# A change to a kernel

A Trainium2 kernel in Tile for eight cores. Each change is traced through the code before it is run; then its result is given, and at the end why.

## The inputs

From the reference program:

~~~python
D_MODEL = 1024
BATCH = 1
SEQ = 256
DEPTH = 2
HEAD_DIM = 64
D_MIX = D_MODEL
N_HEADS_TOTAL = D_MIX // HEAD_DIM
N_HEADS_DIL = N_HEADS_TOTAL // 2
N_LRU_BLOCKS = N_HEADS_TOTAL // 4
N_HEADS_SB = N_HEADS_TOTAL // 4
W_DIL = N_HEADS_DIL * HEAD_DIM
W_LRU = N_LRU_BLOCKS * HEAD_DIM
W_SB = N_HEADS_SB * HEAD_DIM
D_IN = 4 * W_DIL + 2 * W_LRU + 4 * W_SB
ROPE_DIM = HEAD_DIM // 4
ROPE_THETA = 500000.0
DILATED_PATTERNS = ((128, 1), (512, 4), (2048, 16))
CONV_WIDTH = 4
LRU_C = 8.0
Q_BLOCK = 128
EPS = 1e-6
kernel_name = 'hybrid_dilated_rglru_stickbreaking'
_drawn_inputs = setup_float32
def setup_float32(seed: int = 0) -> dict:
    key = jax.random.key(0)
    ks = jax.random.split(key, 13)
    f32 = jnp.float32
    x = jax.random.normal(ks[0], (BATCH, SEQ, D_MODEL), f32)
    norm_gain = 1.0 + 0.02 * jax.random.normal(ks[1], (DEPTH, D_MODEL), f32)
    w_in = jax.random.normal(ks[2], (DEPTH, D_MODEL, D_IN), f32) * D_MODEL ** -0.5
    conv_w = jax.random.normal(ks[3], (DEPTH, CONV_WIDTH, W_LRU), f32) * CONV_WIDTH ** -0.5
    conv_b = 0.01 * jax.random.normal(ks[4], (DEPTH, W_LRU), f32)
    gate_a_w = jax.random.normal(ks[5], (DEPTH, N_LRU_BLOCKS, HEAD_DIM, HEAD_DIM), f32) * HEAD_DIM ** -0.5
    gate_a_b = 0.01 * jax.random.normal(ks[6], (DEPTH, N_LRU_BLOCKS, HEAD_DIM), f32)
    gate_x_w = jax.random.normal(ks[7], (DEPTH, N_LRU_BLOCKS, HEAD_DIM, HEAD_DIM), f32) * HEAD_DIM ** -0.5
    gate_x_b = 0.01 * jax.random.normal(ks[8], (DEPTH, N_LRU_BLOCKS, HEAD_DIM), f32)
    u = jax.random.uniform(ks[9], (DEPTH, W_LRU), f32, minval=0.9, maxval=0.999)
    a0 = u ** (1.0 / LRU_C)
    lru_lambda = jnp.log(a0) - jnp.log1p(-a0)
    w_out = jax.random.normal(ks[10], (DEPTH, D_MIX, D_MODEL), f32) * D_MIX ** -0.5
    final_gain = 1.0 + 0.02 * jax.random.normal(ks[11], (D_MODEL,), f32)
    return {'x': x, 'norm_gain': norm_gain, 'w_in': w_in, 'conv_w': conv_w, 'conv_b': conv_b,
            'gate_a_w': gate_a_w, 'gate_a_b': gate_a_b, 'gate_x_w': gate_x_w, 'gate_x_b': gate_x_b,
            'lru_lambda': lru_lambda, 'w_out': w_out, 'final_gain': final_gain}
def setup_float32(seed=0):
    import zlib
    import numpy as np
    out = dict(_drawn_inputs(seed))
    spreads = {}
    factors = {'norm_gain': 4.688,
     'conv_b': 3.54,
     'gate_a_b': 29.979,
     'gate_x_b': 26.581,
     'final_gain': 8.008}
    for name, (base, spread) in spreads.items():
        noise = np.random.default_rng([zlib.crc32(name.encode()), seed]).standard_normal(out[name].shape)
        drawn = base * np.exp(spread * noise) if base else spread * noise
        out[name] = __import__('jax').numpy.asarray(drawn.astype(out[name].dtype))
    for name, factor in factors.items():
        out[name] = (out[name] * factor).astype(out[name].dtype)
    return out
def setup_inputs():
    return {k: jnp.asarray(v).astype(jnp.bfloat16) for k, v in setup_float32(0).items()}
~~~

## The kernel

This version passes the check below.

~~~python
import numpy as np
import ml_dtypes
from concourse import mybir
import concourse.bass as bass
BF = mybir.dt.bfloat16
F32 = mybir.dt.float32
HF = mybir.dt.float16
AF = mybir.ActivationFunctionType
ALU = mybir.AluOpType
AX = mybir.AxisListType
ET = mybir.EngineType
NEG = -30000.0
EPS = 1e-6
LOW = -43.0
A0, B0, L0, G0, V0, NC = 0, 128, 256, 384, 512, 608
CORES = ("core_a", "core_b", "hbm")
PAIR = ("core_a", "core_b")
GROUPS = [list(range(8))]
def input_shard_spec():
    return {
        "w_out": (None, None, CORES),
        "conv_w": (None, None, PAIR),
        "conv_b": (None, PAIR),
        "gate_a_w": (None, PAIR, None, "hbm"),
        "gate_a_b": (None, PAIR, "hbm"),
        "gate_x_w": (None, PAIR, None, "hbm"),
        "gate_x_b": (None, PAIR, "hbm"),
        "lru_lambda": (None, CORES),
        "final_gain": (CORES,),
    }
def _tables():
    bf = ml_dtypes.bfloat16
    q = np.arange(128)[:, None]
    k = np.arange(128)[None, :]
    def logc(delta):
        c = ((delta >= 0) & (delta <= 128)).astype(np.float64)
        c += (delta >= 0) & (delta % 4 == 0)
        c += (delta >= 0) & (delta % 16 == 0)
        v = np.where(c > 0, np.log(np.maximum(c, 1)), NEG)
        return v
    cb = np.stack([logc(q - k), logc(128 + q - k), logc(q - k)], axis=1).astype(np.float16)
    pos = np.arange(256, dtype=np.float64)
    inv = 500000.0 ** (-np.arange(0, 16, 2, dtype=np.float64) / 16)
    ang = inv[:, None] * pos[None, :]
    s = 8.0 ** -0.5
    c16 = np.concatenate([np.cos(ang), np.cos(ang)], 0) * s
    s16 = np.concatenate([-np.sin(ang), np.sin(ang)], 0) * s
    rope = np.concatenate([c16, s16], 0).astype(np.float32)
    sel = np.zeros((8, 64, 32))
    for r in range(8):
        for j in range(32):
            sel[r, (r % 2) * 32 + j, j] = 1.0
    return cb, rope, sel.astype(bf)
def flat(ap):
    return ap.rearrange("p a b -> p (a b)")
def kernel(tc, ins, outs):
    nc = tc.nc
    out = outs[0]
    x_d, w_d, wo_d = ins["x"], ins["w_in"], ins["w_out"]
    cb_np, rope_np, sel_np = _tables()
    cb_d = nc.inline_tensor(cb_np, name="cb")
    rope_d = nc.inline_tensor(rope_np, name="rope")
    sel_d = nc.inline_tensor(sel_np, name="sel")
    V, S, P, T = nc.vector, nc.scalar, nc.gpsimd, nc.tensor
    with tc.sbuf_pool(name="sb", bufs=1) as sb, tc.psum_pool(name="ps", bufs=1) as ps, \
            nc.allow_non_contiguous_dma(reason="small parameter loads"), \
            tc.manual_schedule(engines={ET.PE, ET.Activation, ET.DVE, ET.SP, ET.Pool}):
        def tl(shape, dt, name):
            return sb.tile(shape, dt, name=name)
        def pt(shape, tag, dt=F32):
            return ps.tile(shape, dt, tag=tag, name=tag)
        xn = tl([128, 2, 1024], BF, "xn")
        ng = tl([8, 128], BF, "ng")
        gw = tl([64, 2, 96], BF, "gw")
        gbr = tl([1, 2, 64], BF, "gbr")
        cw = tl([64, 2, 4], BF, "cw")
        cvb = tl([64, 2], BF, "cvb")
        lam = tl([32, 2], BF, "lam")
        nc.sync.dma_start(out=xn[:, 0, :], in_=x_d[0, 0:128, :])
        nc.scalar.dma_start(out=xn[:, 1, :], in_=x_d[0, 128:256, :])
        nc.scalar.dma_start(out=ng[:], in_=ins["norm_gain"][0, :].rearrange("(k p) -> k p", p=128))
        S.preload_act_table_set("natural_log_exp_and_others")
        pid = nc.sync.partition_id()
        pair = pid >> 1
        w = [tl([128, 8, NC], BF, f"w{l}") for l in range(2)]
        wo = [tl([128, 8, 128], BF, f"wo{l}") for l in range(2)]
        def wload(l, c0, n, src):
            nc.sync.dma_start(
                out=w[l][:, :, c0:c0 + n],
                in_=w_d[l].rearrange("(k p) e -> p k e", p=128)[:, :, bass.ds(src, n)])
        def wload_qk(l):
            wload(l, A0, 64, pid * 64)
            wload(l, B0, 64, pid * 64 + 512)
        def wload_gates(l):
            wload(l, G0, 64, pid * 64 + 1536)
            wload(l, G0 + 64, 32, pid * 32 + 2304)
            wload(l, G0 + 96, 32, pid * 32 + 3328)
        def wload_v(l):
            wload(l, V0 + 64, 32, pid * 32 + 3072)
            wload(l, V0, 64, pid * 64 + 1024)
        def wload_x(l):
            wload(l, L0, 64, pair * 64 + 2048)
        def wload_qs(l):
            wload(l, A0 + 64, 64, pair * 64 + 2560)
        def wload_ks(l):
            wload(l, B0 + 64, 64, pair * 64 + 2816)
        def woload(l):
            nc.sync.dma_start(out=wo[l][0:64, :, :], in_=wo_d[l, 0:512, :].rearrange("(r p) e -> p r e", p=64))
            nc.sync.dma_start(out=wo[l][64:96, :, :], in_=wo_d[l, 512:768, :].rearrange("(r p) e -> p r e", p=32))
            nc.sync.dma_start(out=wo[l][96:128, :, :], in_=wo_d[l, 768:1024, :].rearrange("(r p) e -> p r e", p=32))
        xs_nat = tl([128, 2, 128], BF, "xs_nat")
        hgb = tl([128, 1], BF, "hgb")
        wload_qk(0)
        nc.sync.dma_start(out=gw[:, 0, 64:96], in_=sel_d[bass.ds(pid, 1), :, :].rearrange("a i o -> i (a o)"))
        wload_x(0)
        wload_qs(0)
        wload_ks(0)
        wload_gates(0)
        wload_v(0)
        nc.sync.dma_start(out=xs_nat[:], in_=x_d[0].rearrange("(t p) d -> p t d", p=128)[:, :, bass.ds(pid * 128, 128)])
        nc.sync.dma_start(out=hgb[:], in_=ins["norm_gain"][1, bass.ds(pid * 128, 128)].rearrange("(p a) -> p a", a=1))
        woload(0)
        wload_x(1)
        wload_qk(1)
        wload_qs(1)
        wload_gates(1)
        def prep_rot(l, c):
            dst = L0 + (64 if c == A0 else 96)
            P.tensor_copy(w[l][:, :, dst:dst + 8], w[l][:, :, c + 8:c + 16])
            P.tensor_copy(w[l][:, :, dst + 8:dst + 16], w[l][:, :, c:c + 8])
        zer = tl([128, 256], HF, "zer")
        V.memset(zer[:], 0.0)
        for l in range(2):
            V.memset(w[l][:, :, L0 + 80:L0 + 96], 0.0)
            V.memset(w[l][:, :, L0 + 112:L0 + 128], 0.0)
        gen = tl([128, 8, 128], HF, "gen")
        V.memset(gen[:, 0, :], 0.0)
        P.affine_select(out=gen[:, 0, :], in_=gen[:, 0, :], pattern=[[-1, 128]], base=0, channel_multiplier=1, compare_op=ALU.not_equal, fill=1.0)
        rope = tl([128, 2, 256], F32, "rope")
        V.memset(rope[:, 0, :], 8.0 ** -0.5)
        V.memset(rope[:, 1, :], 0.0)
        P.dma_start(out=gw[:, :, 0:32], in_=ins["gate_a_w"][:, 0, :, :].rearrange("l i o -> i l o"))
        P.dma_start(out=gw[:, :, 32:64], in_=ins["gate_x_w"][:, 0, :, :].rearrange("l i o -> i l o"))
        P.dma_start(out=cw[:], in_=ins["conv_w"][:, :, :].rearrange("l w c -> c l w"))
        P.dma_start(out=rope[0:16, 0, :], in_=rope_d[0:16, :])
        P.dma_start(out=rope[64:80, 1, :], in_=rope_d[16:32, :])
        P.dma_start(out=lam[:], in_=ins["lru_lambda"][:, :].rearrange("l c -> c l"))
        P.dma_start(out=cvb[:], in_=ins["conv_b"][:, :].rearrange("l c -> c l"))
        prep_rot(0, A0)
        P.dma_start(out=gbr[:, :, 0:32], in_=ins["gate_a_b"][:, 0, :].unsqueeze(0))
        P.dma_start(out=gbr[:, :, 32:64], in_=ins["gate_x_b"][:, 0, :].unsqueeze(0))
        prep_rot(0, B0)
        cb = tl([128, 3, 128], HF, "cbt")
        P.dma_start(out=cb[:], in_=cb_d[:, :, :])
        V.memset(gen[:, 1:4, :], 0.0)
        for i in (1, 3):
            P.affine_select(out=gen[:, i, :], in_=gen[:, i, :], pattern=[[1, 128]], base=0, channel_multiplier=-1, compare_op=ALU.is_gt, fill=NEG)
        V.memset(gen[:, 4, :], -1.0)
        P.affine_select(out=gen[:, 4, :], in_=gen[:, 4, :], pattern=[[-1, 128]], base=0, channel_multiplier=1, compare_op=ALU.is_ge, fill=0.0)
        V.memset(gen[:, 5, :], -1.0)
        V.memset(gen[:, 6:8, :], 0.0)
        shc = flat(gen[:, 6:8, :])
        P.affine_select(out=shc, in_=shc, pattern=[[-1, 256]], base=1, channel_multiplier=1, compare_op=ALU.not_equal, fill=1.0)
        ident, zmask, tri, mones = gen[:, 0, :], gen[:, 1:4, :], gen[:, 4, :], gen[:, 5, :]
        fg = tl([128, 128], BF, "fg")
        P.dma_start(out=fg[:], in_=ins["final_gain"][:].partition_broadcast(128))
        onesr = tl([128, 128], HF, "onesr")
        V.memset(onesr[:], 1.0)
        onec = tl([128, 1], BF, "onec")
        V.memset(onec[:], 1.0 / 1024)
        epst = tl([128, 1], F32, "epst")
        V.memset(epst[:], EPS)
        xl = [tl([65, 259], HF, f"xl{l}") for l in range(2)]
        wc = [tl([65, 4, 96], BF, f"wc{l}") for l in range(2)]
        for l in range(2):
            V.memset(xl[l][0:64, 0:3], 0.0)
            V.memset(xl[l][64:65, :], 1.0)
            V.memset(wc[l][64:65, :, :], 0.0)
        dmy = pt([128, 256], "D")
        def dummy(n):
            for _ in range(n):
                T.matmul(dmy[:], zer[:, 0:128], zer[:], start=True, stop=True)
        def prep_conv(l, eng):
            if l == 1:
                eng.tensor_copy(gw[:, 1, 64:96], gw[:, 0, 64:96])
            for j in range(4):
                eng.tensor_scalar(wc[l][0:64, j, :], gw[:, l, :], cwf[:, l, j:j + 1], None, ALU.mult)
        dummy(18)
        cwf = tl([64, 2, 4], F32, "cwf")
        hgain = tl([128, 1], F32, "hgain")
        lamf = tl([32, 2], F32, "lamf")
        le = tl([32, 2], F32, "le")
        lsl = tl([32, 2], F32, "lsl")
        ss = tl([128, 3], F32, "ss")
        junk = tl([128, 1024], BF, "junk")
        junk2 = tl([128, 1024], BF, "junk2")
        S.activation(junk[:], xn[:, 0, :], AF.Square, accum_out=ss[:, 0:1])
        V.scalar_tensor_tensor(junk2[:, 0:512], xn[:, 1, 0:512], 1.0, xn[:, 1, 0:512], ALU.mult, ALU.mult, accum_out=ss[:, 1:2])
        S.activation(junk2[:, 512:1024], xn[:, 1, 512:1024], AF.Square, accum_out=ss[:, 2:3])
        V.tensor_tensor(ss[:, 1:2], ss[:, 1:2], ss[:, 2:3], ALU.add)
        rs = tl([128, 2], F32, "rs")
        dr = tl([128, 2, 128], HF, "dr")
        S.activation(rs[:], ss[:, 0:2], AF.Ln, scale=1.0 / 1024, bias=epst[:])
        S.activation(rs[:], rs[:], AF.Exp, scale=-0.5)
        ngp = pt([128, 8], "m")
        ngT = tl([128, 8], F32, "ngT")
        T.matmul(ngp[:], ng[:], gen[0:8, 0, 0:8], start=True, stop=True)
        V.tensor_copy(ngT[:], ngp[:])
        for t in range(2):
            V.tensor_scalar(dr[:, t, :], ident, rs[:, t:t + 1], None, ALU.mult)
        V.tensor_copy(cwf[:], cw[:])
        dummy(2)
        hT = tl([128, 8, 256], HF, "hT")
        def trans(k):
            tp = pt([128, 256], ("tp1", "Z", "B", "A", "m", "G")[k % 6])
            for t in range(2):
                T.matmul(tp[:, t * 128:(t + 1) * 128], xn[:, t, k * 128:(k + 1) * 128], dr[:, t, :], start=(t == 0), stop=(t == 1))
            if k % 2 == 0:
                V.tensor_scalar(hT[:, k, :], tp[:], ngT[:, k:k + 1], None, ALU.mult)
            else:
                S.mul(hT[:, k, :], tp[:], ngT[:, k:k + 1])
        def prep_bias(l):
            bp = pt([1, 96], "m")
            T.matmul(bp[:], cvb[:, l:l + 1], gw[:, l, :], start=True, stop=True)
            V.tensor_tensor(wc[l][64:65, 3, 0:64], bp[:, 0:64], gbr[:, l, :], ALU.add)
            V.tensor_copy(wc[l][64:65, 3, 64:96], bp[:, 64:96])
        prep_conv(1, P)
        prep_rot(1, A0)
        prep_rot(1, B0)
        yall = [tl([128, 8, 256], HF, f"yall{l}") for l in range(2)]
        hall = tl([128, 8, 256], BF, "hall")
        hg = tl([128, 256], BF, "hg")
        sqo = tl([128, 256], BF, "sqo")
        ssp = tl([128, 2], F32, "ssp")
        ssall = tl([128, 8, 2], F32, "ssall")
        hown = tl([128, 256], BF, "hown")
        for l in range(2):
            W = w[l]
            h = hT if l == 0 else hall
            def mm(p, c0, n, k):
                T.matmul(p, W[:, k, c0:c0 + n], h[:, k, :], start=(k == 0), stop=(k == 7))
            def projT(tag, c0, n):
                p = pt([128, 256], tag)
                for k in range(8):
                    mm(p[0:n, :], c0, n, k)
                return p
            gs = tl([128, 256], F32, f"gs{l}")
            eg = tl([128, 256], F32, f"eg{l}")
            sg = tl([128, 256], F32, f"sg{l}")
            eri = tl([64, 256], F32, f"eri{l}")
            Cr, Sr, rbc, rtok = rope[:, 0, :], rope[:, 1, :], None, None
            if l == 0:
                pL = pt([128, 256], "L")
                for k in range(8):
                    trans(k)
                    if k >= 6:
                        mm(pL[:], L0, 128, k - 6)
                for k in range(2, 8):
                    mm(pL[:], L0, 128, k)
                prep_conv(0, V)
                S.copy(xl[l][0:64, 3:259], pL[0:64, :])
                prep_bias(0)
                V.tensor_copy(rope[96:112, 1, :], rope[64:80, 1, :])
                V.tensor_copy(lamf[:], lam[:])
                S.activation(le[:], lamf[:], AF.Abs)
                S.activation(le[:], le[:], AF.Exp, scale=-1.0)
                S.activation(le[:], le[:], AF.Ln, bias=1.0)
                V.tensor_scalar(lamf[:], lamf[:], 0.0, 8.0, ALU.min, ALU.mult)
                V.scalar_tensor_tensor(lsl[:], le[:], -8.0, lamf[:], ALU.mult, ALU.add)
            else:
                ssr = tl([128, 2], F32, "ssr")
                V.tensor_reduce(ssr[:], ssall[:].rearrange("p r t -> p t r"), AX.X, ALU.add)
                rtok = tl([128, 2], F32, "rtok")
                S.activation(rtok[:], ssr[:], AF.Ln, bias=epst[:])
                S.activation(rtok[:], rtok[:], AF.Exp, scale=-0.5)
                dr2 = tl([128, 2, 128], HF, "dr2")
                rp = pt([128, 256], "Z")
                pL = pt([128, 256], "L")
                for k in range(3):
                    mm(pL[:], L0, 128, k)
                for t in range(2):
                    V.tensor_scalar(dr2[:, t, :], ident, rtok[:, t:t + 1], None, ALU.mult)
                    T.matmul(rp[:, t * 128:(t + 1) * 128], onesr[:], dr2[:, t, :], start=(t == 0), stop=(t == 1))
                for k in range(3, 8):
                    mm(pL[:], L0, 128, k)
                pG = pt([128, 256], "G")
                for k in range(4):
                    mm(pG[:], G0, 128, k)
                rbc = tl([128, 256], F32, "rbc")
                S.copy(rbc[:], rp[:])
                crt = tl([128, 2, 256], F32, "crt")
                V.tensor_tensor(xl[l][0:64, 3:259], pL[0:64, :], rbc[0:64, :], ALU.mult)
                P.tensor_tensor(crt[:, 1, :], rope[:, 1, :], rbc[:], ALU.mult)
                Cr, Sr = crt[:, 0, :], crt[:, 1, :]
            def gates_in():
                if l == 0:
                    S.copy(gs[:], pG[:])
                else:
                    V.tensor_tensor(gs[:], pG[:], rbc[:], ALU.mult)
                V.tensor_scalar(eg[:], gs[:], LOW, None, ALU.max)
                S.activation(eg[:], eg[:], AF.Exp, scale=-1.0)
            qT = tl([128, 256], HF, f"qT{l}")
            kT = tl([128, 256], HF, f"kT{l}")
            if l == 0:
                pA = projT("A", A0, 128)
            pg = pt([96, 256], "m")
            for j in range(4):
                T.matmul(pg[:], wc[l][:, j, :], xl[l][:, j:j + 256], start=(j == 0), stop=(j == 3))
            V.tensor_scalar(eri[:], pg[0:64, :], LOW, None, ALU.max)
            S.activation(eri[:], eri[:], AF.Exp, scale=-1.0)
            S.activation(eri[:], eri[:], AF.Ln, bias=1.0)
            S.activation(eri[:], eri[:], AF.Exp, scale=-1.0)
            if l == 1:
                for k in range(4, 8):
                    mm(pG[:], G0, 128, k)
                gates_in()
                V.tensor_tensor(crt[:, 0, :], rope[:, 0, :], rbc[:], ALU.mult)
                pA = projT("A", A0, 128)
            V.tensor_tensor(qT[:], pA[:], Cr, ALU.mult)
            pB = projT("B", B0, 128)
            if l == 0:
                pG = projT("G", G0, 128)
            pR = pL
            la = tl([128, 4, 256], F32, f"la{l}")
            a, ix, m, hl = (la[64:96, i, :] for i in range(4))
            S.activation(a, eri[0:32, :], AF.Exp, scale=lsl[:, l:l + 1])
            P.tensor_tensor(m, a, a, ALU.mult)
            if l == 1:
                S.activation(eg[:], eg[:], AF.Ln, bias=1.0)
                S.activation(eg[:], eg[:], AF.Exp, scale=-1.0)
                P.tensor_tensor(sg[:], gs[:], eg[:], ALU.mult)
            tqk = tl([32, 2, 256], HF, f"tqk{l}")
            V.tensor_tensor(tqk[:, 0, :], pR[64:96, :], Sr[64:96, :], ALU.mult)
            V.tensor_tensor(tqk[:, 1, :], pR[96:128, :], Sr[96:128, :], ALU.mult)
            V.tensor_tensor(qT[0:32, :], qT[0:32, :], tqk[:, 0, :], ALU.add)
            V.tensor_tensor(ix, pg[64:96, :], eri[32:64, :], ALU.mult)
            V.tensor_tensor(kT[:], pB[:], Cr, ALU.mult)
            V.tensor_tensor(kT[0:32, :], kT[0:32, :], tqk[:, 1, :], ALU.add)
            pZ = pt([128, 3, 128], "Z")
            T.matmul(flat(pZ[:]), ident, flat(zmask), start=True, stop=False)
            pS = pt([128, 3, 128], "A")
            T.matmul(flat(pS[:]), ident, flat(cb[:]), start=True, stop=False)
            pW = pt([128, 3, 128], "L")
            T.matmul(flat(pW[:]), ident, flat(zmask), start=True, stop=False)
            T.matmul(flat(pZ[:, 0:2, :]), kT[64:128, 0:128], qT[64:128, :], start=False, stop=False)
            T.matmul(pZ[:, 2, :], kT[64:128, 128:256], qT[64:128, 128:256], start=False, stop=True)
            T.matmul(pS[:, 0, :], qT[0:64, 0:128], kT[0:64, 0:128], start=False, stop=False)
            T.matmul(flat(pS[:, 1:3, :]), qT[0:64, 128:256], kT[0:64, :], start=False, stop=True)
            ez = tl([128, 3, 128], F32, f"ez{l}")
            V.tensor_scalar(ez[:], pZ[:], -LOW, None, ALU.min)
            S.activation(ez[:], ez[:], AF.Exp)
            S.activation(ez[:], ez[:], AF.Ln, bias=1.0)
            S.activation(m, m, AF.Ln, scale=-0.9999999, bias=1.0)
            nm = tl([128, 2], F32, f"nm{l}")
            V.tensor_reduce(nm[:, 0:1], pS[:, 0, :], AX.X, ALU.max, negate=True)
            V.tensor_reduce(nm[:, 1:2], flat(pS[:, 1:3, :]), AX.X, ALU.max, negate=True)
            pe = tl([128, 3, 128], HF, f"pe{l}")
            sm = tl([128, 2], F32, f"sm{l}")
            S.activation(pe[:, 0, :], pS[:, 0, :], AF.Exp, bias=nm[:, 0:1], accum_out=sm[:, 0:1])
            S.activation(flat(pe[:, 1:3, :]), flat(pS[:, 1:3, :]), AF.Exp, bias=nm[:, 1:2], accum_out=sm[:, 1:2])
            S.activation(m, m, AF.Exp, scale=0.5)
            P.tensor_tensor(ix, ix, m, ALU.mult)
            pv = pt([128, 2, 96], "tp1")
            for t in range(2):
                for k in range(8):
                    T.matmul(pv[:, t, :], h[:, k, t * 128:(t + 1) * 128], W[:, k, V0:V0 + 96], start=(k == 0), stop=(k == 7))
            dummy(4)
            sp = tl([128, 3, 128], HF, f"sp{l}")
            V.scalar_tensor_tensor(sp[:], pZ[:], 30000.0, ez[:], ALU.min, ALU.max)
            v = tl([128, 2, 96], HF, f"v{l}")
            if l == 0:
                V.tensor_copy(v[:], pv[:])
            else:
                for t in range(2):
                    V.tensor_scalar(v[:, t, :], pv[:, t, :], rtok[:, t:t + 1], None, ALU.mult)
            T.matmul(flat(pW[:]), tri, flat(sp[:]), start=False, stop=False)
            T.matmul(pW[:, 1, :], mones, sp[:, 2, :], start=False, stop=True)
            dummy(2)
            stick = tl([128, 3, 128], HF, f"stick{l}")
            S.activation(stick[:], pW[:], AF.Exp)
            if l == 0:
                gates_in()
                S.activation(eg[:], eg[:], AF.Ln, bias=1.0)
            rsm = tl([128, 2], F32, f"rsm{l}")
            dg = tl([128, 2, 128], HF, f"dg{l}")
            V.reciprocal(rsm[:], sm[:])
            for t in range(2):
                V.tensor_scalar(dg[:, t, :], ident, rsm[:, t:t + 1], None, ALU.mult)
            pPT = pt([128, 3, 128], "B")
            pT = tl([128, 3, 128], HF, f"pT{l}")
            for b in range(3):
                T.matmul(pPT[:, b, :], pe[:, b, :], dg[:, min(b, 1), :], start=True, stop=True)
            dummy(1)
            S.copy(pT[:], pPT[:])
            if l == 0:
                S.activation(eg[:], eg[:], AF.Exp, scale=-1.0)
                P.tensor_tensor(sg[:], gs[:], eg[:], ALU.mult)
            pd = pt([128, 2, 32], "tp1")
            T.matmul(pd[:, 0, :], shc[:, 0:128], v[:, 0, 64:96], start=True, stop=False)
            T.matmul(pd[:, 1, :], shc[:, 128:256], v[:, 0, 64:96], start=False, stop=False)
            T.matmul(pd[:, 1, :], shc[:, 0:128], v[:, 1, 64:96], start=False, stop=True)
            dv = tl([128, 2, 32], HF, f"dv{l}")
            V.tensor_tensor(dv[:], pd[:], v[:, :, 64:96], ALU.subtract)
            y = tl([128, 256], HF, f"y{l}")
            V.tensor_tensor_scan(hl, a, ix, 0.0, ALU.mult, ALU.add)
            P.tensor_tensor(y[64:96, :], hl, sg[64:96, :], ALU.mult)
            dummy(2)
            py = pt([64, 256], "B")
            T.matmul(py[:], v[:, 0, 0:64], flat(pT[:, 0:2, :]), start=True, stop=False)
            T.matmul(py[:, 128:256], v[:, 1, 0:64], pT[:, 2, :], start=False, stop=True)
            pys = pt([32, 256], "Z")
            T.matmul(pys[:], v[:, 0, 64:96], shc, start=True, stop=False)
            T.matmul(pys[:, 128:256], v[:, 1, 64:96], shc[:, 0:128], start=False, stop=False)
            T.matmul(pys[:], dv[:, 0, :], flat(stick[:, 0:2, :]), start=False, stop=False)
            T.matmul(pys[:, 128:256], dv[:, 1, :], stick[:, 2, :], start=False, stop=True)
            V.tensor_tensor(y[0:64, :], py[:], sg[0:64, :], ALU.mult)
            V.tensor_tensor(y[96:128, :], pys[:], sg[96:128, :], ALU.mult)
            Y = yall[l]
            pieces, groups = ((64, 96), (0, 64), (96, 128)), ((0, 96), (96, 128))
            with tc.collective(replica_groups=GROUPS, shared_outs=[Y[:]], sems=3) as cc:
                incs = [cc.remote_dma_broadcast_einops(Y[p0:p1], y[p0:p1, :], remote_sem=cc.sems[i], repeat="R p f -> S p R f")
                        for i, (p0, p1) in enumerate(pieces)]
                for i, (p0, p1) in enumerate(pieces):
                    cc.wait_inc(cc.sems[i], incs[i], acquire=[Y[p0:p1]])
            if l == 0:
                V.memset(w[1][:, 0, B0 + 64:B0 + 65], 0.0)
                V.memset(w[1][:, 0, V0:V0 + 1], 0.0)
                V.memset(w[1][:, 0, V0 + 64:V0 + 65], 0.0)
                wload_ks(1)
                wload_v(1)
                prep_bias(1)
                V.tensor_copy(hgain[:], hgb[:])
                po = pt([128, 256], "A")
                for t in range(2):
                    T.matmul(po[:, t * 128:(t + 1) * 128], xs_nat[:, t, :], ident, start=(t == 0), stop=False)
                dummy(12)
                for i, (p0, p1) in enumerate(groups):
                    for r in range(8):
                        T.matmul(po[:], wo[0][p0:p1, r, :], Y[p0:p1, r, :], start=False, stop=(r == 7 and i == 1))
                S.mul(hg[:, 0:128], po[:, 0:128], hgain[:])
                S.activation(sqo[:], po[:], AF.Square)
                S.mul(hg[:, 128:256], po[:, 128:256], hgain[:])
                pss = pt([128, 2], "B")
                for t in range(2):
                    T.matmul(pss[:, t:t + 1], sqo[:, t * 128:(t + 1) * 128], onec[:], start=(t == 0), stop=(t == 1))
                V.tensor_copy(ssp[:], pss[:])
                V.tensor_copy(hown[:], po[:])
                dummy(12)
                with tc.collective(replica_groups=GROUPS, shared_outs=[hall[:], ssall[:]], sems=2) as cc:
                    inc = cc.remote_dma_broadcast_einops(hall[:, :, 0:128], hg[:, 0:128], remote_sem=cc.sems[0], repeat="R p f -> S p R f")
                    inc2 = cc.remote_dma_broadcast_einops(ssall[:], ssp[:], remote_sem=cc.sems[1], repeat="R p f -> S p R f")
                    inc += cc.remote_dma_broadcast_einops(hall[:, :, 128:256], hg[:, 128:256], remote_sem=cc.sems[0], repeat="R p f -> S p R f")
                    cc.wait_inc(cc.sems[1], inc2, acquire=[ssall[:]])
                    cc.wait_inc(cc.sems[0], inc, acquire=[hall[:]])
                V.memset(wo[1][:, 0, 0:1], 0.0)
                woload(1)
            else:
                fin = tl([128, 130], F32, "fin")
                finb = fin[:, 0:128].bitcast(BF)
                finall = tl([128, 8, 130], F32, "finall")
                fss = fin[:, 128:130]
                po = [pt([128, 128], "AG"[t]) for t in range(2)]
                for t in range(2):
                    T.matmul(po[t][:], hown[:, t * 128:(t + 1) * 128], ident, start=True, stop=False)
                dummy(12)
                for i, (p0, p1) in enumerate(groups):
                    for t in range(2):
                        for r in range(8):
                            T.matmul(po[t][:], Y[p0:p1, r, t * 128:(t + 1) * 128], wo[1][p0:p1, r, :], start=False, stop=(r == 7 and i == 1))
                for t in range(2):
                    S.activation(junk[:, 0:128], po[t][:], AF.Square, accum_out=fss[:, t:t + 1])
                    V.tensor_tensor(finb[:, t * 128:(t + 1) * 128], po[t][:], fg[:], ALU.mult)
                with tc.collective(replica_groups=GROUPS, shared_outs=[finall[:]], sems=1) as cc:
                    inc = cc.remote_dma_broadcast_einops(finall[:], fin[:], remote_sem=cc.sems[0], repeat="R p f -> S p R f")
                    cc.wait_inc(cc.sems[0], inc, acquire=[finall[:]])
                fr = tl([128, 2], F32, "fr")
                V.tensor_reduce(fr[:], finall[:, :, 128:130].rearrange("p r t -> p t r"), AX.X, ALU.add)
                S.activation(fr[:], fr[:], AF.Ln, scale=1.0 / 1024, bias=epst[:])
                S.activation(fr[:], fr[:], AF.Exp, scale=-0.5)
                ot = tl([128, 2, 1024], BF, "ot")
                for t in range(2):
                    V.tensor_scalar(ot[:, t, :].rearrange("p (r c) -> p r c", r=8), finall[:, :, t * 64:(t + 1) * 64].bitcast(BF), fr[:, t:t + 1], None, ALU.mult)
                    eng = nc.sync if t == 0 else nc.scalar
                    eng.dma_start(out=out[0, t * 128:(t + 1) * 128, :], in_=ot[:, t, :])
~~~

## The check

Each version is built for the chip and then run in the instruction-level simulator with its race detector on. The run must end, and the outputs must be finite and agree with the reference within bounds. A version can fail by a data race, a semaphore race, a deadlock, NaN or inf, wrong values, a read of memory that it has not written, or a refusal by the build. The simulator fills memory that was never written with NaN and refuses most reads of bytes that still belong to an earlier tile. Tile gives a tile its slot at its first write; tiles of one tag take their slots in the order in which the code first writes them, while other ready work may be reordered; a deadlock over slots is found when the kernel is built. The race detector takes semaphore waits and drains, with what follows from them, as order. Queue order serves between TensorE's matmuls and transposes, except in the row-tile case below; on another engine it does not order a compute instruction's write after an earlier compute instruction's read, whatever the distance. It also counts as data races, when nothing orders them, two engines on one PSUM bank and 32-partition quadrant, reads included; two matmuls from different row tiles of one tiling mode into one bank and quadrant; and two Pool instructions in which different Q7 cores both read or both write the same 16 partitions, the cores being counted from each operand's start partition. A wait on an engine's compute instruction covers its earlier compute instructions. Most reads of SBUF or PSUM bytes last written under another tensor's name are refused, padding included.

## Change 1, to the kernel above

~~~diff
--- before.py
+++ after.py
@@ -72,7 +72,8 @@
         xn = tl([128, 2, 1024], BF, "xn")
         ng = tl([8, 128], BF, "ng")
         gw = tl([64, 2, 96], BF, "gw")
-        gbr = tl([1, 2, 64], BF, "gbr")
+        gbt = tl([96, 2], BF, "gbt")
+        bcol = tl([96, 2], F32, "bcol")
         cw = tl([64, 2, 4], BF, "cw")
         cvb = tl([64, 2], BF, "cvb")
         lam = tl([32, 2], BF, "lam")
@@ -147,8 +148,8 @@
         P.dma_start(out=lam[:], in_=ins["lru_lambda"][:, :].rearrange("l c -> c l"))
         P.dma_start(out=cvb[:], in_=ins["conv_b"][:, :].rearrange("l c -> c l"))
         prep_rot(0, A0)
-        P.dma_start(out=gbr[:, :, 0:32], in_=ins["gate_a_b"][:, 0, :].unsqueeze(0))
-        P.dma_start(out=gbr[:, :, 32:64], in_=ins["gate_x_b"][:, 0, :].unsqueeze(0))
+        P.dma_start(out=gbt[0:32, :], in_=ins["gate_a_b"][:, 0, :].rearrange("l c -> c l"))
+        P.dma_start(out=gbt[32:64, :], in_=ins["gate_x_b"][:, 0, :].rearrange("l c -> c l"))
         prep_rot(0, B0)
         cb = tl([128, 3, 128], HF, "cbt")
         P.dma_start(out=cb[:], in_=cb_d[:, :, :])
@@ -170,12 +171,11 @@
         V.memset(onec[:], 1.0 / 1024)
         epst = tl([128, 1], F32, "epst")
         V.memset(epst[:], EPS)
-        xl = [tl([65, 259], HF, f"xl{l}") for l in range(2)]
-        wc = [tl([65, 4, 96], BF, f"wc{l}") for l in range(2)]
+        xl = [tl([64, 259], HF, f"xl{l}") for l in range(2)]
+        wc = [tl([64, 4, 96], BF, f"wc{l}") for l in range(2)]
         for l in range(2):
-            V.memset(xl[l][0:64, 0:3], 0.0)
-            V.memset(xl[l][64:65, :], 1.0)
-            V.memset(wc[l][64:65, :, :], 0.0)
+            V.memset(xl[l][:, 0:3], 0.0)
+        V.memset(gbt[64:96, :], 0.0)
         dmy = pt([128, 256], "D")
         def dummy(n):
             for _ in range(n):
@@ -184,7 +184,7 @@
             if l == 1:
                 eng.tensor_copy(gw[:, 1, 64:96], gw[:, 0, 64:96])
             for j in range(4):
-                eng.tensor_scalar(wc[l][0:64, j, :], gw[:, l, :], cwf[:, l, j:j + 1], None, ALU.mult)
+                eng.tensor_scalar(wc[l][:, j, :], gw[:, l, :], cwf[:, l, j:j + 1], None, ALU.mult)
         dummy(18)
         cwf = tl([64, 2, 4], F32, "cwf")
         hgain = tl([128, 1], F32, "hgain")
@@ -220,15 +220,12 @@
             else:
                 S.mul(hT[:, k, :], tp[:], ngT[:, k:k + 1])
         def prep_bias(l):
-            bp = pt([1, 96], "m")
-            T.matmul(bp[:], cvb[:, l:l + 1], gw[:, l, :], start=True, stop=True)
-            V.tensor_tensor(wc[l][64:65, 3, 0:64], bp[:, 0:64], gbr[:, l, :], ALU.add)
-            V.tensor_copy(wc[l][64:65, 3, 64:96], bp[:, 64:96])
+            bp = pt([96, 1], "G")
+            T.matmul(bp[:], gw[:, l, :], cvb[:, l:l + 1], start=True, stop=True)
+            V.tensor_tensor(bcol[:, l:l + 1], bp[:], gbt[:, l:l + 1], ALU.add)
         prep_conv(1, P)
-        prep_rot(1, A0)
-        prep_rot(1, B0)
         yall = [tl([128, 8, 256], HF, f"yall{l}") for l in range(2)]
-        hall = tl([128, 8, 256], BF, "hall")
+        hall = tl([128, 2, 8, 128], BF, "hall")
         hg = tl([128, 256], BF, "hg")
         sqo = tl([128, 256], BF, "sqo")
         ssp = tl([128, 2], F32, "ssp")
@@ -236,30 +233,75 @@
         hown = tl([128, 256], BF, "hown")
         for l in range(2):
             W = w[l]
-            h = hT if l == 0 else hall
-            def mm(p, c0, n, k):
-                T.matmul(p, W[:, k, c0:c0 + n], h[:, k, :], start=(k == 0), stop=(k == 7))
-            def projT(tag, c0, n):
+            Y = yall[l]
+            sends = tc.collective(replica_groups=GROUPS, shared_outs=[Y[:]], sems=3)
+            ycc = sends.__enter__()
+            def hk(k, t=None):
+                if l == 0:
+                    return hT[:, k, :] if t is None else hT[:, k, t * 128:(t + 1) * 128]
+                return hall[:, :, k, :] if t is None else hall[:, t, k, :]
+            def projT(tag, c0):
                 p = pt([128, 256], tag)
                 for k in range(8):
-                    mm(p[0:n, :], c0, n, k)
+                    T.matmul(p[:], W[:, k, c0:c0 + 128], hk(k), start=(k == 0), stop=(k == 7))
                 return p
+            def half(p, c0, t):
+                for k in range(8):
+                    T.matmul(p[:, t * 128:(t + 1) * 128], W[:, k, c0:c0 + 128], hk(k, t), start=(k == 0 and t == 0), stop=(k == 7 and t == 1))
             gs = tl([128, 256], F32, f"gs{l}")
             eg = tl([128, 256], F32, f"eg{l}")
             sg = tl([128, 256], F32, f"sg{l}")
             eri = tl([64, 256], F32, f"eri{l}")
+            qT = tl([128, 256], HF, f"qT{l}")
+            kT = tl([128, 256], HF, f"kT{l}")
             Cr, Sr, rbc, rtok = rope[:, 0, :], rope[:, 1, :], None, None
             if l == 0:
                 pL = pt([128, 256], "L")
+                def mmL(k):
+                    T.matmul(pL[:], W[:, k, L0:L0 + 128], hk(k), start=(k == 0), stop=(k == 7))
                 for k in range(8):
                     trans(k)
                     if k >= 6:
-                        mm(pL[:], L0, 128, k - 6)
+                        mmL(k - 6)
                 for k in range(2, 8):
-                    mm(pL[:], L0, 128, k)
+                    mmL(k)
                 prep_conv(0, V)
-                S.copy(xl[l][0:64, 3:259], pL[0:64, :])
+                S.copy(xl[l][:, 3:259], pL[0:64, :])
+                pA = projT("A", A0)
                 prep_bias(0)
+            else:
+                pL = pt([128, 256], "L")
+                pA = pt([128, 256], "A")
+                half(pL, L0, 0)
+                half(pA, A0, 0)
+                ssr = tl([128, 2], F32, "ssr")
+                V.tensor_reduce(ssr[:], ssall[:].rearrange("p r t -> p t r"), AX.X, ALU.add)
+                rtok = tl([128, 2], F32, "rtok")
+                S.activation(rtok[:], ssr[:], AF.Ln, bias=epst[:])
+                S.activation(rtok[:], rtok[:], AF.Exp, scale=-0.5)
+                dr2 = tl([128, 2, 128], HF, "dr2")
+                rp = pt([128, 256], "Z")
+                for t in range(2):
+                    V.tensor_scalar(dr2[:, t, :], ident, rtok[:, t:t + 1], None, ALU.mult)
+                    T.matmul(rp[:, t * 128:(t + 1) * 128], onesr[:], dr2[:, t, :], start=(t == 0), stop=(t == 1))
+                rbc = tl([128, 256], F32, "rbc")
+                S.copy(rbc[:], rp[:])
+                crt = tl([128, 2, 256], F32, "crt")
+                half(pL, L0, 1)
+                half(pA, A0, 1)
+                V.tensor_tensor(xl[l][:, 3:259], pL[0:64, :], rbc[0:64, :], ALU.mult)
+                P.tensor_tensor(crt[:, 1, :], rope[:, 1, :], rbc[:], ALU.mult)
+                V.tensor_tensor(crt[:, 0, :], rope[:, 0, :], rbc[:], ALU.mult)
+                Cr, Sr = crt[:, 0, :], crt[:, 1, :]
+            pg = pt([96, 256], "m")
+            for j in range(4):
+                T.matmul(pg[:], wc[l][:, j, :], xl[l][:, j:j + 256], start=(j == 0), stop=(j == 3))
+            V.tensor_tensor(qT[:], pA[:], Cr, ALU.mult)
+            V.tensor_scalar(eri[:], pg[0:64, :], bcol[0:64, l:l + 1], LOW, ALU.add, ALU.max)
+            S.activation(eri[:], eri[:], AF.Exp, scale=-1.0)
+            S.activation(eri[:], eri[:], AF.Ln, bias=1.0)
+            S.activation(eri[:], eri[:], AF.Exp, scale=-1.0)
+            if l == 0:
                 V.tensor_copy(rope[96:112, 1, :], rope[64:80, 1, :])
                 V.tensor_copy(lamf[:], lam[:])
                 S.activation(le[:], lamf[:], AF.Abs)
@@ -267,75 +309,20 @@
                 S.activation(le[:], le[:], AF.Ln, bias=1.0)
                 V.tensor_scalar(lamf[:], lamf[:], 0.0, 8.0, ALU.min, ALU.mult)
                 V.scalar_tensor_tensor(lsl[:], le[:], -8.0, lamf[:], ALU.mult, ALU.add)
-            else:
-                ssr = tl([128, 2], F32, "ssr")
-                V.tensor_reduce(ssr[:], ssall[:].rearrange("p r t -> p t r"), AX.X, ALU.add)
-                rtok = tl([128, 2], F32, "rtok")
-                S.activation(rtok[:], ssr[:], AF.Ln, bias=epst[:])
-                S.activation(rtok[:], rtok[:], AF.Exp, scale=-0.5)
-                dr2 = tl([128, 2, 128], HF, "dr2")
-                rp = pt([128, 256], "Z")
-                pL = pt([128, 256], "L")
-                for k in range(3):
-                    mm(pL[:], L0, 128, k)
-                for t in range(2):
-                    V.tensor_scalar(dr2[:, t, :], ident, rtok[:, t:t + 1], None, ALU.mult)
-                    T.matmul(rp[:, t * 128:(t + 1) * 128], onesr[:], dr2[:, t, :], start=(t == 0), stop=(t == 1))
-                for k in range(3, 8):
-                    mm(pL[:], L0, 128, k)
-                pG = pt([128, 256], "G")
-                for k in range(4):
-                    mm(pG[:], G0, 128, k)
-                rbc = tl([128, 256], F32, "rbc")
-                S.copy(rbc[:], rp[:])
-                crt = tl([128, 2, 256], F32, "crt")
-                V.tensor_tensor(xl[l][0:64, 3:259], pL[0:64, :], rbc[0:64, :], ALU.mult)
-                P.tensor_tensor(crt[:, 1, :], rope[:, 1, :], rbc[:], ALU.mult)
-                Cr, Sr = crt[:, 0, :], crt[:, 1, :]
-            def gates_in():
-                if l == 0:
-                    S.copy(gs[:], pG[:])
-                else:
-                    V.tensor_tensor(gs[:], pG[:], rbc[:], ALU.mult)
-                V.tensor_scalar(eg[:], gs[:], LOW, None, ALU.max)
-                S.activation(eg[:], eg[:], AF.Exp, scale=-1.0)
-            qT = tl([128, 256], HF, f"qT{l}")
-            kT = tl([128, 256], HF, f"kT{l}")
-            if l == 0:
-                pA = projT("A", A0, 128)
-            pg = pt([96, 256], "m")
-            for j in range(4):
-                T.matmul(pg[:], wc[l][:, j, :], xl[l][:, j:j + 256], start=(j == 0), stop=(j == 3))
-            V.tensor_scalar(eri[:], pg[0:64, :], LOW, None, ALU.max)
-            S.activation(eri[:], eri[:], AF.Exp, scale=-1.0)
-            S.activation(eri[:], eri[:], AF.Ln, bias=1.0)
-            S.activation(eri[:], eri[:], AF.Exp, scale=-1.0)
-            if l == 1:
-                for k in range(4, 8):
-                    mm(pG[:], G0, 128, k)
-                gates_in()
-                V.tensor_tensor(crt[:, 0, :], rope[:, 0, :], rbc[:], ALU.mult)
-                pA = projT("A", A0, 128)
-            V.tensor_tensor(qT[:], pA[:], Cr, ALU.mult)
-            pB = projT("B", B0, 128)
-            if l == 0:
-                pG = projT("G", G0, 128)
-            pR = pL
+            pB = projT("B", B0)
+            pG = projT("G", G0)
             la = tl([128, 4, 256], F32, f"la{l}")
             a, ix, m, hl = (la[64:96, i, :] for i in range(4))
             S.activation(a, eri[0:32, :], AF.Exp, scale=lsl[:, l:l + 1])
             P.tensor_tensor(m, a, a, ALU.mult)
-            if l == 1:
-                S.activation(eg[:], eg[:], AF.Ln, bias=1.0)
-                S.activation(eg[:], eg[:], AF.Exp, scale=-1.0)
-                P.tensor_tensor(sg[:], gs[:], eg[:], ALU.mult)
+            if l == 0:
+                S.copy(gs[:], pG[:])
             tqk = tl([32, 2, 256], HF, f"tqk{l}")
-            V.tensor_tensor(tqk[:, 0, :], pR[64:96, :], Sr[64:96, :], ALU.mult)
-            V.tensor_tensor(tqk[:, 1, :], pR[96:128, :], Sr[96:128, :], ALU.mult)
-            V.tensor_tensor(qT[0:32, :], qT[0:32, :], tqk[:, 0, :], ALU.add)
-            V.tensor_tensor(ix, pg[64:96, :], eri[32:64, :], ALU.mult)
+            V.tensor_tensor(tqk[:, 0, :], pL[64:96, :], Sr[64:96, :], ALU.mult)
+            V.tensor_tensor(tqk[:, 1, :], pL[96:128, :], Sr[96:128, :], ALU.mult)
             V.tensor_tensor(kT[:], pB[:], Cr, ALU.mult)
             V.tensor_tensor(kT[0:32, :], kT[0:32, :], tqk[:, 1, :], ALU.add)
+            V.tensor_tensor(qT[0:32, :], qT[0:32, :], tqk[:, 0, :], ALU.add)
             pZ = pt([128, 3, 128], "Z")
             T.matmul(flat(pZ[:]), ident, flat(zmask), start=True, stop=False)
             pS = pt([128, 3, 128], "A")
@@ -350,23 +337,29 @@
             V.tensor_scalar(ez[:], pZ[:], -LOW, None, ALU.min)
             S.activation(ez[:], ez[:], AF.Exp)
             S.activation(ez[:], ez[:], AF.Ln, bias=1.0)
-            S.activation(m, m, AF.Ln, scale=-0.9999999, bias=1.0)
             nm = tl([128, 2], F32, f"nm{l}")
             V.tensor_reduce(nm[:, 0:1], pS[:, 0, :], AX.X, ALU.max, negate=True)
             V.tensor_reduce(nm[:, 1:2], flat(pS[:, 1:3, :]), AX.X, ALU.max, negate=True)
+            V.scalar_tensor_tensor(ix, pg[64:96, :], bcol[64:96, l:l + 1], eri[32:64, :], ALU.add, ALU.mult)
+            if l == 1:
+                V.tensor_tensor(gs[:], pG[:], rbc[:], ALU.mult)
+            S.activation(m, m, AF.Ln, scale=-0.9999999, bias=1.0)
+            S.activation(m, m, AF.Exp, scale=0.5)
+            P.tensor_tensor(ix, ix, m, ALU.mult)
             pe = tl([128, 3, 128], HF, f"pe{l}")
             sm = tl([128, 2], F32, f"sm{l}")
             S.activation(pe[:, 0, :], pS[:, 0, :], AF.Exp, bias=nm[:, 0:1], accum_out=sm[:, 0:1])
             S.activation(flat(pe[:, 1:3, :]), flat(pS[:, 1:3, :]), AF.Exp, bias=nm[:, 1:2], accum_out=sm[:, 1:2])
-            S.activation(m, m, AF.Exp, scale=0.5)
-            P.tensor_tensor(ix, ix, m, ALU.mult)
             pv = pt([128, 2, 96], "tp1")
             for t in range(2):
                 for k in range(8):
-                    T.matmul(pv[:, t, :], h[:, k, t * 128:(t + 1) * 128], W[:, k, V0:V0 + 96], start=(k == 0), stop=(k == 7))
+                    T.matmul(pv[:, t, :], hk(k, t), W[:, k, V0:V0 + 96], start=(k == 0), stop=(k == 7))
             dummy(4)
             sp = tl([128, 3, 128], HF, f"sp{l}")
             V.scalar_tensor_tensor(sp[:], pZ[:], 30000.0, ez[:], ALU.min, ALU.max)
+            V.tensor_scalar(eg[:], gs[:], LOW, None, ALU.max)
+            S.activation(eg[:], eg[:], AF.Exp, scale=-1.0)
+            S.activation(eg[:], eg[:], AF.Ln, bias=1.0)
             v = tl([128, 2, 96], HF, f"v{l}")
             if l == 0:
                 V.tensor_copy(v[:], pv[:])
@@ -378,9 +371,8 @@
             dummy(2)
             stick = tl([128, 3, 128], HF, f"stick{l}")
             S.activation(stick[:], pW[:], AF.Exp)
-            if l == 0:
-                gates_in()
-                S.activation(eg[:], eg[:], AF.Ln, bias=1.0)
+            S.activation(eg[:], eg[:], AF.Exp, scale=-1.0)
+            P.tensor_tensor(sg[:], gs[:], eg[:], ALU.mult)
             rsm = tl([128, 2], F32, f"rsm{l}")
             dg = tl([128, 2, 128], HF, f"dg{l}")
             V.reciprocal(rsm[:], sm[:])
@@ -392,9 +384,6 @@
                 T.matmul(pPT[:, b, :], pe[:, b, :], dg[:, min(b, 1), :], start=True, stop=True)
             dummy(1)
             S.copy(pT[:], pPT[:])
-            if l == 0:
-                S.activation(eg[:], eg[:], AF.Exp, scale=-1.0)
-                P.tensor_tensor(sg[:], gs[:], eg[:], ALU.mult)
             pd = pt([128, 2, 32], "tp1")
             T.matmul(pd[:, 0, :], shc[:, 0:128], v[:, 0, 64:96], start=True, stop=False)
             T.matmul(pd[:, 1, :], shc[:, 128:256], v[:, 0, 64:96], start=False, stop=False)
@@ -403,7 +392,6 @@
             V.tensor_tensor(dv[:], pd[:], v[:, :, 64:96], ALU.subtract)
             y = tl([128, 256], HF, f"y{l}")
             V.tensor_tensor_scan(hl, a, ix, 0.0, ALU.mult, ALU.add)
-            P.tensor_tensor(y[64:96, :], hl, sg[64:96, :], ALU.mult)
             dummy(2)
             py = pt([64, 256], "B")
             T.matmul(py[:], v[:, 0, 0:64], flat(pT[:, 0:2, :]), start=True, stop=False)
@@ -413,15 +401,18 @@
             T.matmul(pys[:, 128:256], v[:, 1, 64:96], shc[:, 0:128], start=False, stop=False)
             T.matmul(pys[:], dv[:, 0, :], flat(stick[:, 0:2, :]), start=False, stop=False)
             T.matmul(pys[:, 128:256], dv[:, 1, :], stick[:, 2, :], start=False, stop=True)
+            V.tensor_tensor(y[64:96, :], hl, sg[64:96, :], ALU.mult)
             V.tensor_tensor(y[0:64, :], py[:], sg[0:64, :], ALU.mult)
             V.tensor_tensor(y[96:128, :], pys[:], sg[96:128, :], ALU.mult)
-            Y = yall[l]
+            if l == 0:
+                prep_rot(1, A0)
+                prep_rot(1, B0)
             pieces, groups = ((64, 96), (0, 64), (96, 128)), ((0, 96), (96, 128))
-            with tc.collective(replica_groups=GROUPS, shared_outs=[Y[:]], sems=3) as cc:
-                incs = [cc.remote_dma_broadcast_einops(Y[p0:p1], y[p0:p1, :], remote_sem=cc.sems[i], repeat="R p f -> S p R f")
-                        for i, (p0, p1) in enumerate(pieces)]
-                for i, (p0, p1) in enumerate(pieces):
-                    cc.wait_inc(cc.sems[i], incs[i], acquire=[Y[p0:p1]])
+            incs = [ycc.remote_dma_broadcast_einops(Y[p0:p1], y[p0:p1, :], remote_sem=ycc.sems[i], repeat="R p f -> S p R f")
+                    for i, (p0, p1) in enumerate(pieces)]
+            for i, (p0, p1) in enumerate(pieces):
+                ycc.wait_inc(ycc.sems[i], incs[i], acquire=[Y[p0:p1]])
+            sends.__exit__(None, None, None)
             if l == 0:
                 V.memset(w[1][:, 0, B0 + 64:B0 + 65], 0.0)
                 V.memset(w[1][:, 0, V0:V0 + 1], 0.0)
@@ -430,6 +421,8 @@
                 wload_v(1)
                 prep_bias(1)
                 V.tensor_copy(hgain[:], hgb[:])
+                sends = tc.collective(replica_groups=GROUPS, shared_outs=[hall[:], ssall[:]], sems=3)
+                hcc = sends.__enter__()
                 po = pt([128, 256], "A")
                 for t in range(2):
                     T.matmul(po[:, t * 128:(t + 1) * 128], xs_nat[:, t, :], ident, start=(t == 0), stop=False)
@@ -446,19 +439,20 @@
                 V.tensor_copy(ssp[:], pss[:])
                 V.tensor_copy(hown[:], po[:])
                 dummy(12)
-                with tc.collective(replica_groups=GROUPS, shared_outs=[hall[:], ssall[:]], sems=2) as cc:
-                    inc = cc.remote_dma_broadcast_einops(hall[:, :, 0:128], hg[:, 0:128], remote_sem=cc.sems[0], repeat="R p f -> S p R f")
-                    inc2 = cc.remote_dma_broadcast_einops(ssall[:], ssp[:], remote_sem=cc.sems[1], repeat="R p f -> S p R f")
-                    inc += cc.remote_dma_broadcast_einops(hall[:, :, 128:256], hg[:, 128:256], remote_sem=cc.sems[0], repeat="R p f -> S p R f")
-                    cc.wait_inc(cc.sems[1], inc2, acquire=[ssall[:]])
-                    cc.wait_inc(cc.sems[0], inc, acquire=[hall[:]])
+                inc0 = hcc.remote_dma_broadcast_einops(hall[:, 0], hg[:, 0:128], remote_sem=hcc.sems[0], repeat="R p f -> S p R f")
+                inc1 = hcc.remote_dma_broadcast_einops(ssall[:], ssp[:], remote_sem=hcc.sems[1], repeat="R p f -> S p R f")
+                inc2 = hcc.remote_dma_broadcast_einops(hall[:, 1], hg[:, 128:256], remote_sem=hcc.sems[2], repeat="R p f -> S p R f")
+                hcc.wait_inc(hcc.sems[0], inc0, acquire=[hall[:, 0]])
+                hcc.wait_inc(hcc.sems[1], inc1, acquire=[ssall[:]])
+                hcc.wait_inc(hcc.sems[2], inc2, acquire=[hall[:, 1]])
+                sends.__exit__(None, None, None)
                 V.memset(wo[1][:, 0, 0:1], 0.0)
                 woload(1)
             else:
-                fin = tl([128, 130], F32, "fin")
-                finb = fin[:, 0:128].bitcast(BF)
-                finall = tl([128, 8, 130], F32, "finall")
-                fss = fin[:, 128:130]
+                fin = [tl([128, 65], F32, f"fin{t}") for t in range(2)]
+                finall = [tl([128, 8, 65], F32, f"finall{t}") for t in range(2)]
+                sends = tc.collective(replica_groups=GROUPS, shared_outs=[finall[0][:], finall[1][:]], sems=2)
+                fcc = sends.__enter__()
                 po = [pt([128, 128], "AG"[t]) for t in range(2)]
                 for t in range(2):
                     T.matmul(po[t][:], hown[:, t * 128:(t + 1) * 128], ident, start=True, stop=False)
@@ -468,17 +462,19 @@
                         for r in range(8):
                             T.matmul(po[t][:], Y[p0:p1, r, t * 128:(t + 1) * 128], wo[1][p0:p1, r, :], start=False, stop=(r == 7 and i == 1))
                 for t in range(2):
-                    S.activation(junk[:, 0:128], po[t][:], AF.Square, accum_out=fss[:, t:t + 1])
-                    V.tensor_tensor(finb[:, t * 128:(t + 1) * 128], po[t][:], fg[:], ALU.mult)
-                with tc.collective(replica_groups=GROUPS, shared_outs=[finall[:]], sems=1) as cc:
-                    inc = cc.remote_dma_broadcast_einops(finall[:], fin[:], remote_sem=cc.sems[0], repeat="R p f -> S p R f")
-                    cc.wait_inc(cc.sems[0], inc, acquire=[finall[:]])
+                    S.activation(junk[:, 0:128], po[t][:], AF.Square, accum_out=fin[t][:, 64:65])
+                    V.tensor_tensor(fin[t][:, 0:64].bitcast(BF), po[t][:], fg[:], ALU.mult)
+                incs = [fcc.remote_dma_broadcast_einops(finall[t][:], fin[t][:], remote_sem=fcc.sems[t], repeat="R p f -> S p R f")
+                        for t in range(2)]
+                for t in range(2):
+                    fcc.wait_inc(fcc.sems[t], incs[t], acquire=[finall[t][:]])
+                sends.__exit__(None, None, None)
                 fr = tl([128, 2], F32, "fr")
-                V.tensor_reduce(fr[:], finall[:, :, 128:130].rearrange("p r t -> p t r"), AX.X, ALU.add)
-                S.activation(fr[:], fr[:], AF.Ln, scale=1.0 / 1024, bias=epst[:])
-                S.activation(fr[:], fr[:], AF.Exp, scale=-0.5)
                 ot = tl([128, 2, 1024], BF, "ot")
                 for t in range(2):
-                    V.tensor_scalar(ot[:, t, :].rearrange("p (r c) -> p r c", r=8), finall[:, :, t * 64:(t + 1) * 64].bitcast(BF), fr[:, t:t + 1], None, ALU.mult)
+                    V.tensor_reduce(fr[:, t:t + 1], finall[t][:, :, 64], AX.X, ALU.add)
+                    S.activation(fr[:, t:t + 1], fr[:, t:t + 1], AF.Ln, scale=1.0 / 1024, bias=epst[:])
+                    S.activation(fr[:, t:t + 1], fr[:, t:t + 1], AF.Exp, scale=-0.5)
+                    V.tensor_scalar(ot[:, t, :].rearrange("p (r c) -> p r c", r=8), finall[t][:, :, 0:64].bitcast(BF), fr[:, t:t + 1], None, ALU.mult)
                     eng = nc.sync if t == 0 else nc.scalar
                     eng.dma_start(out=out[0, t * 128:(t + 1) * 128, :], in_=ot[:, t, :])
~~~

### Trace

1. The diff in order.
   - `gbr` goes. `gbt` [96,2] BF and `bcol` [96,2] F32 come, with two DMAs into `gbt[0:32]` and `gbt[32:64]`.
   - `xl` and `wc` lose row 64, with its memsets. `V.memset(gbt[64:96, :], 0.0)` is new.
   - `prep_bias` makes a [96,1] column under PSUM tag "G" instead of "m".
   - `prep_rot(1, ...)` moves after layer 0's `y`.
   - `hall` becomes [128,2,8,128]. `mm` goes; `hk` and `half` come.
   - The collectives are opened early by `__enter__` and closed by `__exit__`.
   - Layer 1 computes pL and pA by halves; pA is made before `pg` in both layers.
   - `eri` and `ix` take the bias from `bcol`: a `tensor_scalar` and a `scalar_tensor_tensor`.
   - The gate chain moves; the product into `y[64:96]` moves from Pool to Vector.
   - The `hall` exchange takes three semaphores. `fin` and `finall` split into two tiles each, with two semaphores.

2. Who writes `gbt` and `bcol`? Rows 0:32 and 32:64 come from the DMAs ([2,32] turned to [32,2]), and rows 64:96 from the memset. So `gbt[:, l:l + 1]` is complete for l = 0 and 1. `bp` is `gw[:, l, :]` transposed times `cvb[:, l:l+1]`, a [96,1] result with K = 64. Layer 1's `gw[:, 1, 64:96]` is written by `prep_conv(1, P)` before `prep_bias(1)`. The column holds gate-a in 0:32, gate-x in 32:64 and the selected conv bias in 64:96, which matches the rows of `pg`. Values close.

3. Tag "G" in order: trans k = 5, bp(0), pG(0), bp(1), pG(1), `po[1]`. Each earlier tile's readers (`hT`, `bcol`, `gs`) are written before the next tile's first write, and none needs a later "G" tile. bp(1) follows layer 0's `S.copy(gs[:], pG[:])`. No slot cycle appears.

4. Does `half` lose a partial sum? For pL, t = 0, k = 0 has start and clears the bank. t = 0, k = 1..7 accumulate on columns 0:128. t = 1, k = 0 has start False and finds columns 128:256 with cleared bits, so it overwrites; k = 7 ends the group. pA sits in its own bank with the same pattern. The Trainium skill's PSUM page gives this per-column rule, and it closes the question.

5. `hk(k)` in layer 1 gives `hall[:, :, k, :]`, 2 x 128 elements against `p[:]` of 256. The element counts agree and token order t*128+f is kept. Whether the matmul builder wants equal ranks is not printed, so no verdict rests on it. `hk(k, t)` is plain [128,128].

6. `hall` exchange: `hall[:, 0]` is [128,8,128], fed by `hg[:, 0:128]` on sems[0]; `ssall` uses sems[1]; `hall[:, 1]` uses sems[2]. Each increment has its own semaphore, and each wait acquires just the bytes it covers. `half(..., 0)` reads `hall[:, 0]`, and `half(..., 1)` reads `hall[:, 1]`. No wait can be met by another transfer's increments.

7. Early opening: the receive buffers `yall0`, `yall1`, `hall`, `ssall` and `finall` have no earlier readers when opened, so an early remote write hits nothing live. At most one context is open at once: Y0 closes before `hcc` opens, `hcc` closes before Y1 opens, and Y1 closes before `fcc` opens. What the builder does on entry is not printed.

8. `fin[t]` is 65 F32: columns 0:64 hold 128 bf16 values and column 64 the square sum. Vector writes 0:64 and `accum_out` writes 64, so all 65 are filled before the send. `finall[t][:, :, 64]` is [128,8], reduced to [128,1], and the bitcast slice is [128,8,128]. Shapes close.

9. Moved operations: `P.tensor_tensor(sg...)` still precedes all `y` products. `V.tensor_tensor(y[64:96, :], hl, sg[64:96, :], ...)` has two SBUF inputs, both starting at partition 64. `prep_rot(1, ...)` writes layer 1's `w` columns L0+64.. before `half(pL, L0, 0)` reads them, and it reads A0 and B0 columns 0:16, which were loaded earlier.

10. Legality of `V.tensor_scalar(eri[:], pg[0:64, :], bcol[0:64, l:l + 1], LOW, ALU.add, ALU.max)`: the tensor input is in PSUM, the F32 pointer scalar starts at partition 0, and the other scalar is an immediate. It has one SBUF input, so it is legal.

11. Legality of `V.scalar_tensor_tensor(ix, pg[64:96, :], bcol[64:96, l:l + 1], eri[32:64, :], ALU.add, ALU.mult)`. Input 0 is in PSUM. The pointer scalar `bcol[64:96]` is in SBUF and starts at partition 64. Input 1, `eri[32:64]`, is in SBUF and starts at partition 32. Is that allowed? The Trainium skill's VectorE page states that the compiler back end compares the start partitions of the SBUF inputs, pointer scalar included, of `tensor_tensor`, `scalar_tensor_tensor` and a few others, and refuses the instruction with NCC_IBIR297 when they differ. Its only stated exemption is a pointer scalar lying in PSUM; `bcol` comes from `tl`, an SBUF tile. Here 64 differs from 32, in both layers.

12. Did the old form meet this rule? It was `V.tensor_tensor(ix, pg[64:96, :], eri[32:64, :], ALU.mult)`, whose only SBUF input was `eri`, so there was nothing to compare. The bias add brings in the second SBUF input. `tensor_scalar` is not in the compared list, so step 10 stands.

13. Weighing: buffers, tags, semaphores and values close in steps 2 to 9, apart from unseen builder behaviour on matmul rank and context entry. The `ix` instruction mixes SBUF start partitions 64 and 32, which does not depend on the schedule and is met at build, before any simulation. The forecast is that the build refuses the kernel at that instruction.

Verdict before the run: the build refuses it (chance of passing: 8 in 100).

### Result

The version passed the check.

## Why change 1 passed

A near version deadlocked:

~~~text
concourse.bass_interp.DeadlockException: Deadlock detected!
Tile D_325 (needed by I-326, InstMatmult from kernel.py::224) is waiting for a slot of tag 'D' (without tag= or offset=, a tile's tag is its name) of pool 'ps' (bufs=1); all of that tag's slots are held by D_203.
If the tiles on a line above must be live at the same time, raise bufs= for their tag or give some of them another tag.
Core 0, ins I-327, InstTensorTensor from kernel.py::225 deadlocked waiting for instruction I-326, InstMatmult from kernel.py::224 to complete in instruction I-327
[cut]
~~~

From that version to this one:

~~~diff
--- before.py
+++ after.py
@@ -221,5 +221,5 @@
                 S.mul(hT[:, k, :], tp[:], ngT[:, k:k + 1])
         def prep_bias(l):
-            bp = pt([96, 1], "D")
+            bp = pt([96, 1], "G")
             T.matmul(bp[:], gw[:, l, :], cvb[:, l:l + 1], start=True, stop=True)
             V.tensor_tensor(bcol[:, l:l + 1], bp[:], gbt[:, l:l + 1], ALU.add)
~~~

The easiest break was the PSUM tag of the new `bp` column in `prep_bias`. The near version gave it "D", the tag of `dmy = pt([128, 256], "D")`. That tile is written by every `dummy(n)` call, and calls such as `dummy(4)` come after `prep_bias(0)`. So D_203 (by its tag, `dmy`) is still held when the bias matmul I-326 needs D_325, and the only slot (bufs=1) cannot be freed: the later dummies stand behind that matmul on TensorE under `tc.manual_schedule`. The `V.tensor_tensor` into `bcol`, I-327, waits for I-326. The rule comes from the message: a tile waits while all slots of its tag are held.

`bp = pt([96, 1], "G")` keeps it right. "G" tiles are first written in this order: trans k = 5, bp(0), pG of layer 0, bp(1), pG of layer 1, `po[1]`. Each is read for the last time before the next is written: by `S.mul` into `hT`, the add into `bcol`, `S.copy(gs[:], pG[:])`, that add again, then `V.tensor_tensor(gs[:], pG[:], rbc[:], ALU.mult)`. A `G` tile therefore never has a use beyond its successor's first write.

The trace in hindsight. Steps 11 and 13 went wrong. Step 11 set `bcol[64:96, l:l + 1]` (start 64) against `eri[32:64, :]` (start 32) in `scalar_tensor_tensor` and took the Trainium skill's VectorE page, which says the compiler back end refuses such inputs with NCC_IBIR297, as decisive for this check. The run accepted the instruction, so page and result disagree; it was assumed unchecked that the check applies that refusal. The printed code alone could not settle that. The pass does not show that the refusal described on the page is absent from that back end.

By the same page's model this is not its trn2 hang: `pg` is in PSUM, so there are not two SBUF tensor inputs; the unequal pointer scalar only holds the next Vector instruction.

Step 3 was right and closed the real risk, but did not compare "G" with "D", whose `dmy` lives on through later dummies. Steps 5 and 7 left builder behaviour open; the build and run got past both. No second fault was named.

To carry over. When a change moves a PSUM tile to another tag with bufs=1 under `tc.manual_schedule`, list that tag's tiles in first-write order and check that each one's last use comes before the next one's first write; a scratch tile written throughout, like `dmy`, leaves no room.
